# A change to a kernel

A Trainium2 kernel in Tile. Each change is traced through the code before it is run; then its result is given, and at the end why.

## The inputs

From the reference program:

~~~python
D_MODEL = 2048
BATCH = 1
SEQ = 256
DEPTH = 2
N_MIXERS = 2
N_MLA_LAYERS = (DEPTH + N_MIXERS - 1) // N_MIXERS
N_DIL_LAYERS = DEPTH // N_MIXERS
ROPE_THETA = 500000.0
NORM_EPS = 1e-6
ATTN_BLOCK = 128
MLA_HEADS = 16
MLA_Q_RANK = 512
MLA_KV_RANK = 512
MLA_NOPE = 128
MLA_ROPE = 64
MLA_V = 128
DIL_GROUPS = ((128, 1), (512, 4), (2048, 16))
DIL_HEADS = 16
DIL_HEAD_DIM = 128
DIL_ROT = DIL_HEAD_DIM // 4
FFN_HIDDEN = 5632
CONV_WIDTH = 3
kernel_name = "hybrid_mla_dilated_convffn"
_drawn_inputs = setup_inputs
def setup_inputs(seed: int = 0) -> dict:
    key = jax.random.key(seed)
    ks = iter(jax.random.split(key, 32))
    def w(shape, fan_in):
        return jax.random.normal(next(ks), shape, jnp.float32) * fan_in ** -0.5
    def gain(shape):
        return 1.0 + 0.01 * jax.random.normal(next(ks), shape, jnp.float32)
    NA, ND = N_MLA_LAYERS, N_DIL_LAYERS
    G = len(DIL_GROUPS)
    return {
        "x": jax.random.normal(next(ks), (BATCH, SEQ, D_MODEL), jnp.float32),
        "positions": jnp.broadcast_to(jnp.arange(SEQ, dtype=jnp.int32), (BATCH, SEQ)),
        "attn_norm": gain((DEPTH, D_MODEL)),
        "ffn_norm": gain((DEPTH, D_MODEL)),
        "final_norm": gain((D_MODEL,)),
        "mla_wq_a": w((NA, D_MODEL, MLA_Q_RANK), D_MODEL),
        "mla_q_norm": gain((NA, MLA_Q_RANK)),
        "mla_wq_b": w((NA, MLA_Q_RANK, MLA_HEADS * (MLA_NOPE + MLA_ROPE)), MLA_Q_RANK),
        "mla_wkv_a": w((NA, D_MODEL, MLA_KV_RANK + MLA_ROPE), D_MODEL),
        "mla_kv_norm": gain((NA, MLA_KV_RANK)),
        "mla_wkv_b": w((NA, MLA_KV_RANK, MLA_HEADS * (MLA_NOPE + MLA_V)), MLA_KV_RANK),
        "mla_wo": w((NA, MLA_HEADS * MLA_V, D_MODEL), MLA_HEADS * MLA_V),
        "dil_w_in": w((ND, D_MODEL, G * 3 * DIL_HEADS * DIL_HEAD_DIM), D_MODEL),
        "dil_wo": w((ND, DIL_HEADS * DIL_HEAD_DIM, D_MODEL), DIL_HEADS * DIL_HEAD_DIM),
        "ffn_w_up": w((DEPTH, D_MODEL, 2 * FFN_HIDDEN), D_MODEL),
        "ffn_conv_w": w((DEPTH, CONV_WIDTH, 2 * FFN_HIDDEN), CONV_WIDTH),
        "ffn_conv_b": 0.01 * jax.random.normal(next(ks), (DEPTH, 2 * FFN_HIDDEN), jnp.float32),
        "ffn_w_down": w((DEPTH, FFN_HIDDEN, D_MODEL), FFN_HIDDEN),
    }
def setup_inputs(seed=0):
    import zlib
    import numpy as np
    out = dict(_drawn_inputs(seed))
    spreads = {}
    factors = {'attn_norm': 8.0,
     'ffn_norm': 5.429,
     'final_norm': 5.878,
     'mla_q_norm': 8.0,
     'mla_kv_norm': 8.0,
     'ffn_conv_b': 5.536}
    for name, (base, spread) in spreads.items():
        noise = np.random.default_rng([zlib.crc32(name.encode()), seed]).standard_normal(out[name].shape)
        drawn = base * np.exp(spread * noise) if base else spread * noise
        out[name] = __import__('jax').numpy.asarray(drawn.astype(out[name].dtype))
    for name, factor in factors.items():
        out[name] = (out[name] * factor).astype(out[name].dtype)
    return out
~~~

## The kernel

This version passes the check below. Parts that the changes do not touch are left out, as marked.

~~~python
from contextlib import ExitStack
import numpy as np
import concourse.bass as bass
import concourse.tile as tile
from concourse import mybir
from concourse.bass import ts
F32 = mybir.dt.float32
F32R = mybir.dt.float32r
BF16 = mybir.dt.bfloat16
I32 = mybir.dt.int32
AF = mybir.ActivationFunctionType
ALU = mybir.AluOpType
PSUM = bass.MemoryType.PSUM
P = 128
T = 256
D = 2048
KC = D // P
EPS = 1e-6
THETA = 500000.0
RANK = 512
RC = RANK // P
HEADS = 16
WS = 1024
NG = 3
GROUPS = ((128, 1), (512, 4), (2048, 16))
FFN = 5632
FB = FFN // P
SEGS = ((0, 11), (11, 22), (22, 33), (33, 44))
HALF = 4 * P
AHEAD = 7
SEVEN = (15, 25, 35)
SINGLES = ((0, 1, 2, 3, 4, 5, 6, 11, 12, 13, 14), tuple(range(19, 25)), tuple(range(29, 35)), tuple(range(39, 44)))
FIRST = 12
PERIODS = ((0, 11, 12, 16, (20, 21, 22)), (11, 22, 23, 27, (31, 32, 33)), (22, 33, 34, 39, (38, 43)))
RATES = (0.85, 0.4, 0.6)
NEG = -1.0e30
G_ATTN, G_FFN, G_FIN, G_Q, G_KV, G_END = 0, 2 * KC, 4 * KC, 5 * KC, 5 * KC + RC, 5 * KC + 2 * RC
M_DIL = P + T
SWAP16 = [(i + 16) % 32 for i in range(32)]
def trunk_kernel(tc, x_d, pos_d, gain_d, conv_d, const_d, mask_d, wqa_d, wkva_d, wqb_d, wkvb_d, wo_d,
                 win_d, dwo_d, wup_d, wdn_d, out_d):
    nc = tc.nc
    with ExitStack() as ctx:
        const = ctx.enter_context(tc.tile_pool(name="const", bufs=1))
        resid = ctx.enter_context(tc.tile_pool(name="resid", bufs=1))
        wsp = ctx.enter_context(tc.tile_pool(name="wsp", bufs=5))
        act = ctx.enter_context(tc.tile_pool(name="act", bufs=16))
        tab = ctx.enter_context(tc.tile_pool(name="tab", bufs=1))
        work = ctx.enter_context(tc.tile_pool(name="work", bufs=4))
        small = ctx.enter_context(tc.tile_pool(name="small", bufs=4))
        hbm = ctx.enter_context(tc.tile_pool(name="hbm", bufs=1, space=bass.MemoryType.DRAM))
        pp = ctx.enter_context(tc.tile_pool(name="pp", bufs=4, space=PSUM))
        pss = ctx.enter_context(tc.tile_pool(name="pss", bufs=2, space=PSUM))
        pst = ctx.enter_context(tc.tile_pool(name="pst", bufs=1, space=PSUM))
        pso = ctx.enter_context(tc.tile_pool(name="pso", bufs=1, space=PSUM))
        ring = {}
        def load(src, n, tok=0):
            some_ahead()
            wide = ring["wide"]
            w = []
            for a in range(0, n, wide):
                m = min(n - a, wide)
                t = ring["pool"].tile([P, wide], F32, name="w", tag="w")
                nc.sync.dma_start(t[:, :m], src[:, a:a + m])
                w += [t[:, c:c + min(m - c, WS)] for c in range(0, m, WS)]
            parts = []
            for i, w in enumerate(w):
                m = w.shape[-1]
                wh = wsp.tile([P, WS], F32R, name="wh", tag="wh")
                wl = wsp.tile([P, WS], F32R, name="wl", tag="wl")
                if i * WS < tok:
                    state["split"] = nc.scalar.activation(wh[:, :m], w, AF.Copy)
                    nc.vector.tensor_sub(wl[:, :m], w, wh[:, :m].bitcast(F32))
                else:
                    for h, t in enumerate((wh, wl)):
                        src2 = w[:, h * WS // 2:(h + 1) * WS // 2].rearrange("p (k c) -> p k c", c=T)
                        t4 = t.rearrange("p (k s c) -> p k s c", s=2, c=T)
                        nc.scalar.activation(t4[:, :, 0, :], src2, AF.Copy)
                        nc.vector.tensor_sub(t4[:, :, 1, :], src2, t4[:, :, 0, :].bitcast(F32))
                parts.append((wh, wl))
            return parts
        def mm3(ps, ah, al, bh, bl, first, last):
            nc.tensor.matmul(ps, al, bh, start=first, stop=False)
            nc.tensor.matmul(ps, ah, bh, start=False, stop=False)
            nc.tensor.matmul(ps, ah, bl, start=False, stop=last)
        state = {"run": 0}
        def runs():
            state["run"] = 1 - state["run"]
            return (1 - state["run"], state["run"])
        def seeded(chunk, pool=pp, name="pp"):
            ps = pool.tile([P, 512], F32, name=name, tag=name)
            dst = ps.rearrange("p (s e a) -> p s e a", s=2, e=2)
            nc.scalar.activation(dst, chunk.unsqueeze(1).to_broadcast([P, 2, 2, P]), AF.Copy, scale=0.5)
            return ps
        def proj(w, xs, n, since=0, upto=None, ps=None, onto=False):
            if ps is None:
                ps = pp.tile([P, 512], F32, name="pp", tag="pp")
            ks = range(since, upto or n)
            order = runs()
            if since == 0:
                state["own", id(ps)] = None if onto else order[0]
            own = state["own", id(ps)]
            for i in order:
                for k in ks:
                    w_k = w[k * P // WS][i][:, k * P % WS:k * P % WS + P]
                    nc.tensor.matmul(ps[:, i * T:], w_k, xs[k][:, :(2 - i) * T], start=(k == 0 and i == own),
                                     stop=(k == n - 1), skip_group_check=(i != own))
            return ps
        def load_tok2(srcs, q):
            some_ahead()
            w = ring["pool"].tile([P, D], F32, name="w", tag="w")
# ... lines 112 to 115 left out
            for h in range(2):
                wh = wsp.tile([P, WS], F32R, name="wh", tag="wh")
                wl = wsp.tile([P, WS], F32R, name="wl", tag="wl")
# ... lines 119 to 124 left out
        def proj_tok2(w, pss_, xs, q):
            for k4, (wh, wl) in enumerate(w):
                k = 4 * q + k4
                for tt, ps in enumerate(pss_):
                    xh, xl = xs[k][:, ts(tt, P)], xs[k][:, T + tt * P:T + (tt + 1) * P]
                    nc.tensor.matmul(ps, xh, wh, start=k == 0, stop=False)
                    nc.tensor.matmul(ps, xl, wh, start=False, stop=False)
                    nc.tensor.matmul(ps, xh, wl, start=False, stop=k == KC - 1)
        def proj_short(w, xs, n, off):
            ps = pp.tile([P, 512], F32, name="pp", tag="pp")
            for k in range(n):
                a = off + k * P
                wh, wl = (t[:, a % WS:a % WS + P] for t in w[a // WS])
                mm3(ps[:, :T], wh, wl, xs[k][:, :T], xs[k][:, T:], k == 0, k == n - 1)
            return ps[:, :T]
        def proj_tok_short(pieces, xs, tt):
            ps = pp.tile([P, 512], F32, name="pp", tag="pp")
            n = 4 * len(pieces)
            for k in range(n):
                w = pieces[k // 4][k % 4 // 2][:, k % 2 * 2 * T:(k % 2 + 1) * 2 * T]
                mm3(ps[:, :T], xs[k][:, ts(tt, P)], xs[k][:, T + tt * P:T + (tt + 1) * P],
                    w[:, :T], w[:, T:], k == 0, k == n - 1)
            return ps[:, :T]
        pending = []
        steps = []
        ahead = []
        made = {}
        state["credit"] = state["rate"] = 0.0
        def half_of(layer, rows, j):
            if layer == 1:
                return rows if j is None else rows[:, j * WS:(j + 1) * WS]
            if j is None:
                return rows.rearrange("p (k c) -> p k c", c=P)
            return rows.rearrange("p (k j c) -> j p k c", j=2, c=P)[j]
        def plan_sums(layer, fours):
            copies, adds = [], []
            for fb0 in fours:
                t = {i: hbm.tile([4, P, WS], F32, name=f"t{i}_{layer}_{fb0}") for i in (1, 2, 3, 4)}
# ... lines 163 to 171 left out
                    last = (t[4][f], t[2][f])
                adds.append(last)
            late = 6
            for n in range(len(copies) + late):
                ahead.append((copies[n] if n < len(copies) else None, adds[n - late] if n >= late else None))
        def some_ahead():
            state["credit"] += state["rate"]
            while state["credit"] >= 1 and ahead:
                state["credit"] -= 1
                c, a = ahead.pop(0)
                made_by = []
                if c:
                    made_by.append(nc.gpsimd.dma_start(*c))
                if a:
                    made_by.append(nc.gpsimd.dma_start(*a, accum_op=ALU.add, max_dma_last_dim=WS))
                for i in made_by:
                    tc.add_manual_dep(i.ins, state["split"].ins.name, mybir.DependencyInfo(
                        mybir.DependencyClass.Sync, mybir.DependencyReason.SCHED_ONLY), reason="pace")
        def nothing():
            pass
        def together(*fs):
            return lambda: [f() for f in fs]
        def flush():
            while pending:
                e, ps = pending.pop(0)
                e(ps)
        def unit(project, evacuate):
            ps = project()
            if steps:
                steps.pop(0)()
            flush()
            pending.append((evacuate, ps))
        def joined(ps):
            t = work.tile([P, T], F32, name="lo", tag="lo", bufs=2)
            nc.scalar.activation(t, ps[:, T:], AF.Copy)
            u = work.tile([P, T], F32, name="sum", tag="tmp")
            nc.vector.tensor_add(u, ps[:, :T], t)
            return u
        ones = const.tile([P, 1], F32, name="ones")
        nc.vector.memset(ones, 1.0)
        gains = const.tile([P, G_END], F32, name="gains")
        xq = [resid.tile([P, 4 * T], F32, name=f"x{q}", tag=f"x{q}") for q in range(4)]
        xt = [xq[k // 4][:, ts(k % 4, T)] for k in range(KC)]
        def load_x(k, n, queue=nc.sync):
            queue.dma_start(xq[k // 4][:, k % 4 * T:(k % 4 + n) * T], x_d[:, k * T:(k + n) * T])
        zero = work.tile([P, T], F32, name="zero", tag="lo", bufs=2)
        nc.vector.memset(zero, 0.0)
        zero = zero.bitcast(BF16)
        idle = pss.tile([P, 512], F32, name="idle", tag="ps")
        def busy(n):
            for _ in range(n):
                nc.tensor.matmul(idle, zero[:, :P], zero, start=True, stop=True)
        busy(9)
        load_x(0, 1, nc.scalar)
        nc.scalar.dma_start(gains, gain_d)
        warm = const.tile([P, 1], F32, name="warm")
        nc.scalar.activation(warm, ones, AF.Copy)
        cst = const.tile([P, 4 + P], F32, name="cst")
        ident = cst[:, 4:4 + P]
        negh = const.tile([P, 2], F32, name="negh")
        nc.gpsimd.memset(negh, -0.5)
        xs = [None] * KC
        dil_rope = []
        def squares(src, i, name, adder=nc.vector):
            if i == 0:
                acc = small.tile([P, T], F32, name="acc", tag="acc", bufs=1)
                state[name] = acc
                nc.scalar.activation(acc, src, AF.Square)
            else:
                sq = small.tile([P, T], F32, name="sq", tag="sq", bufs=1)
                nc.scalar.activation(sq, src, AF.Square)
                adder.tensor_add(state[name], state[name], sq)
        def split(dst, src, gcol):
            nc.scalar.activation(dst[0], src, AF.Copy, scale=gcol)
            nc.vector.scalar_tensor_tensor(dst[1], src, gcol, dst[0].bitcast(F32),
                                           op0=ALU.mult, op1=ALU.subtract)
        def chunk_ready(k, goff, paired=False, sq=True):
            x = resid.tile([P, 2 * T], F32R, name=f"xs{k}", tag=f"xs{k}")
            dst, src = (x[:, :T], x[:, T:]), xt[k]
            if paired:
                dst = tuple(d.rearrange("p (e a) -> p e a", e=2) for d in dst)
                src = src.rearrange("p (a e) -> p e a", e=2)
            split(dst, src, gains[:, goff + k:goff + k + 1])
            if sq:
                squares(xt[k], k, "x")
            xs[k] = x
        def sumsq(name, paired=False, last=None):
            acc = state[name]
            acc = acc.rearrange("p (a e) -> p e a", e=2) if paired else acc.rearrange("p (e a) -> p e a", e=2)
            ps = pso.tile([P, 512], F32, name="po", tag="po")
            for tt in range(2):
                nc.tensor.matmul(ps[:, tt:tt + 1], acc[:, tt, :], ones, start=True, stop=last is None)
                if last is not None:
                    nc.tensor.matmul(ps[:, tt:tt + 1], last[:, ts(tt, P)], ones, start=False, stop=True)
            return ps[:, 0:2]
        def spread(col, name, pool):
            ps = pso.tile([P, 512], F32, name="po", tag="po")
            for tt in range(2):
                nc.tensor.matmul(ps[:, ts(tt, P)], col[:, tt:tt + 1].to_broadcast([P, P]), ident,
                                 start=True, stop=True)
            if pool is None:
                return ps[:, :T]
            t = pool.tile([P, T], F32, name=name, tag=name)
            nc.vector.tensor_copy(t, ps[:, :T])
            return t
        def rstd_x(paired=False, last=None):
            ps = sumsq("x", paired, last)
            ms = small.tile([P, 2], F32, name="ms", tag="ms")
            nc.vector.tensor_scalar(ms, ps, 1.0 / D, EPS, op0=ALU.mult, op1=ALU.add)
            r = small.tile([P, 2], F32, name="rcol", tag="rcol")
            nc.gpsimd.tensor_tensor(r, ms, negh, op=ALU.pow)
            return r
        def rstd_rank(name, rcol):
            ps = sumsq(name)
            r2 = small.tile([P, 2], F32, name="r2", tag="r2")
            nc.vector.tensor_mul(r2, rcol, rcol)
            ms = small.tile([P, 2], F32, name="ms", tag="ms")
            nc.vector.scalar_tensor_tensor(ms, ps, 1.0 / RANK, r2, op0=ALU.mult, op1=ALU.mult)
            nc.vector.tensor_scalar(ms, ms, EPS, None, op0=ALU.add)
            s = small.tile([P, 2], F32, name="s2", tag="s2")
            nc.gpsimd.tensor_tensor(s, ms, negh, op=ALU.pow)
            nc.vector.tensor_mul(s, s, rcol)
            return s
        def softmax(p, ps, mask, scale):
            mx = small.tile([P, 1], F32, name="mx", tag="mx")
            nc.vector.tensor_tensor_reduce(out=p, in0=ps, in1=mask, scale=scale, scalar=-3.0e38,
                                           op0=ALU.add, op1=ALU.max, accum_out=mx)
            nm = small.tile([P, 1], F32, name="nm", tag="nm")
            nc.vector.tensor_scalar(nm, mx, -1.0, None, op0=ALU.mult)
            sm = small.tile([P, 1], F32, name="sm", tag="sm")
            nc.scalar.activation(p, p, AF.Exp, bias=nm, accum_out=sm)
            rs = small.tile([P, 1], F32, name="rs", tag="rs")
            nc.vector.reciprocal(rs, sm)
            nc.vector.tensor_scalar(p, p, rs, None, op0=ALU.mult)
        def transpose_p(blocks, dst):
            for a in range(0, len(blocks), 4):
                part = blocks[a:a + 4]
                ps = pst.tile([P, 512], F32, name="pt", tag="pt")
                for i, b in enumerate(part):
                    nc.tensor.transpose(ps[:, ts(i, P)], b, ident)
                n = len(part) * P
                nc.scalar.activation(dst[:, a * P:a * P + n], ps[:, :n], AF.Copy)
        def split_to(dst, src):
            n = src.shape[-1]
            nc.scalar.activation(dst[:, :n], src, AF.Copy)
            nc.vector.tensor_sub(dst[:, n:], src, dst[:, :n].bitcast(F32))
        def split_act(ps):
            o = act.tile([P, 2 * T], F32R, name="a", tag="a")
            split_to(o, ps)
            return o
        def tokens(k, paired=False):
            return xt[k].rearrange("p (a e) -> p e a" if paired else "p (e a) -> p e a", e=2)
        def add_residual(k, ps):
            for a in (ps[:, :T], ps[:, T:]):
                nc.vector.tensor_add(xt[k], xt[k], a)
        def keep_residual(k, ps, paired=False):
            t = work.tile([P, T], F32, name="lo", tag="lo", bufs=2)
            nc.scalar.activation(t, ps[:, T:], AF.Copy)
            hi, lo = (a.rearrange("p (e a) -> p e a", e=2) for a in (ps[:, :T], t))
            nc.vector.tensor_add(tokens(k, paired), hi, lo)
        def out_proj(w_d, os, goff, onto=False, then=None):
            def bank(b):
                return seeded(tokens(b, True)) if onto else None
            def finish(b, ps):
                if onto:
                    keep_residual(b, ps, True)
                else:
                    add_residual(b, ps)
                chunk_ready(b, goff)
            flush()
            steps[:] = [s for s in steps if s is not nothing]
            early = []
            while steps:
                steps.pop(0)()
                if steps:
                    steps.pop(0)()
                b = len(early)
                w = load(w_d[b], D, tok=D)
                early.append((w, proj(w, os, KC, upto=HEADS - 2, ps=bank(b), onto=onto)))
            for b, (w, ps) in enumerate(early):
                proj(w, os, KC, since=HEADS - 2, ps=ps)
                finish(b, ps)
            if then:
                steps.append(then)
            for b in range(len(early), KC):
                w = load(w_d[b], D, tok=D)
                ps = bank(b)
                unit(lambda: proj(w, os, KC, ps=ps, onto=onto), lambda ps, b=b: finish(b, ps))
            flush()
        def rope_tables(fcol, rows, name, pos, pool):
            a = work.tile([P, T], F32, name="ang", tag="tmp")
            n = work.tile([P, T], F32, name="nrot", tag="tmp")
# ... lines 364 to 376 left out
            c = pool.tile([P, T], F32, name="c" + name, tag="c" + name)
            s = pool.tile([P, T], F32, name="s" + name, tag="s" + name)
# ... lines 379 to 384 left out
        def rope(dst, ps, ctab, stab, rows):
            sh = work.tile([P, T], F32, name="sh", tag="tmp")
            r = slice(0, rows)
            nc.vector.tensor_mul(dst, ps, ctab)
            nc.vector.stream_shuffle(sh[r], ps[r], SWAP16)
            nc.vector.tensor_mul(sh[r], sh[r], stab[r])
            nc.vector.tensor_add(dst[r], dst[r], sh[r])
        def mla():
            mask = lat.tile([P, P + T], F32, name="mask")
            def keep_rank(name, b, res, ps):
                t = work.tile([P, T], F32, name="lo", tag="lo", bufs=2)
                nc.scalar.activation(t, ps[:, T:], AF.Copy)
                a = lat.tile([P, T], F32, name=f"rank{b}", tag=f"rank{b}")
                nc.vector.tensor_add(a, ps[:, :T], t)
                squares(a, b, name)
                res.append(a)
            st = {}
            def x_col():
                st["r"] = rstd_x()
            def x_spread():
                st["rb"] = spread(st["r"], "rb", tab)
            def rank_col(name):
                st[name] = rstd_rank(name, st["r"])
            def normed(name, raw, goff):
                s_b = spread(st[name], name, None)
                st[name + "n"] = []
                for b, a in enumerate(raw):
                    nc.vector.tensor_mul(a, a, s_b)
                    h = lat.tile([P, 2 * T], F32R, name=f"{name}h{b}")
                    split((h[:, :T], h[:, T:]), a, gains[:, goff + b:goff + b + 1])
                    st[name + "n"].append(h)
            pos_f = lat.tile([P, T], F32, name="pos_f")
            heads_of = lat.tile([P, 2], F32, name="heads_of")
            for i in range(2):
                for e in range(2):
                    nc.gpsimd.memset(heads_of[64 * i:64 * i + 64, e:e + 1], float(i == e))
            def latent_tables():
                pos_i = work.tile([P, T], I32, name="pos_i", tag="tmp")
                nc.sync.dma_start(pos_i, pos_d.partition_broadcast(P))
                nc.vector.tensor_copy(pos_f, pos_i)
                st["m"] = rope_tables(0, P, "m", pos_f.rearrange("p (e a) -> p e a", e=2), lat)
            def dilated_tables():
                dil_rope.extend(rope_tables(1, 32, "d", pos_f.rearrange("p (a e) -> p e a", e=2), tab))
            qa, ckv = [], []
            banks = [pp.tile([P, 512], F32, name="pp", tag="pp") for _ in range(RC)]
            late = 5
            for k in range(KC):
                n = 1 if k < 4 else 2
                if k % 4 == 0:
                    w = ring["pool"].tile([P, D], F32, name="w", tag="w")
                if k % 2 == 0:
                    wh = wsp.tile([P, WS], F32R, name="wh", tag="wh")
                    wl = wsp.tile([P, WS], F32R, name="wl", tag="wl")
                c = k % 2 * RANK
                if k % n == 0:
                    a = k % 4 * RANK
                    nc.sync.dma_start(w[:, a:a + n * RANK], wqa_d[k // 4][:, a:a + n * RANK])
                    if k > 0:
                        load_x(k, n)
                if k == 0:
                    chunk_ready(k, G_ATTN, sq=False)
                m = min(n, 2) * RANK
                if k % min(n, 2) == 0:
                    a = k % 4 * RANK
                    nc.scalar.activation(wh[:, c:c + m], w[:, a:a + m], AF.Copy)
                    nc.vector.tensor_sub(wl[:, c:c + m], w[:, a:a + m], wh[:, c:c + m].bitcast(F32))
                if k > 0:
                    chunk_ready(k, G_ATTN, sq=False)
                order = runs()
                for i in order:
                    for b in range(RC):
                        cb = c + b * P
                        nc.tensor.matmul(banks[b][:, i * T:], (wh, wl)[i][:, cb:cb + P], xs[k][:, :(2 - i) * T],
                                         start=(k == 0 and i == 0), stop=(k == KC - 1), skip_group_check=(i == 1))
                if k >= late:
                    squares(xt[k - late], k - late, "x", nc.gpsimd)
            for k in range(KC - late, KC):
                squares(xt[k], k, "x", nc.gpsimd)
            for b in range(RC):
                keep_rank("sq", b, qa, banks[b])
            nc.sync.dma_start(cst, const_d)
            nc.sync.dma_start(mask, mask_d[:, :M_DIL])
            steps.extend([nothing, together(x_col, lambda: rank_col("sq")),
                          together(x_spread, lambda: normed("sq", qa, G_Q)), latent_tables])
            for b in range(RC):
                w = load(wkva_d[b], D, tok=D)
                ps = pss.tile([P, 512], F32, name="ps", tag="ps") if b == 0 else None
                unit(lambda: proj(w, xs, KC, ps=ps), lambda ps, b=b: keep_rank("skv", b, ckv, ps))
            kpe = lat.tile([P, T], F32, name="kpe")
            kpes = lat.tile([P, 2 * T], F32R, name="kpes")
            def keep_kpe(ps):
                ps = joined(ps)
                nc.vector.tensor_mul(ps, ps, st["rb"])
                rope(kpe, ps, *st["m"], P)
                split_to(kpes, kpe)
            w = load(wkva_d[RC], D, tok=D)
            flush()
            steps.append(lambda: rank_col("skv"))
            unit(lambda: proj(w, xs, KC), keep_kpe)
            state["rate"] = RATES[0]
            steps.append(lambda: normed("skv", ckv, G_KV))
            scale = float((128 + 64) ** -0.5)
            os = []
            spare = {"k1": [0, 1, 2, 3], "q1": [4, 5, 6, 7], "v0": [8, 9], "pt0": [10, 11], "qps": [12, 13, 14, 15]}
            def split_tile(what):
                i = spare[what].pop(0)
                spare[what].append(i)
                return resid.tile([P, 2 * T], F32R, name=what, tag=f"xs{i}")
            def project(j):
                wq = load(wqb_d[j], 3 * RC * P, tok=D)
                wkv = load(wkvb_d[j], 4 * RC * P, tok=WS)
                h = {}
                def keep_q(e, ps):
                    q0 = att.tile([P, P], F32, name="q0", tag="q0", bufs=4)
                    nc.scalar.activation(q0, ps[:, :P], AF.Copy)
                    q1 = split_tile("q1")[:, :T]
                    split_to(q1, ps[:, P:])
                    h["q", e] = (q0, q1)
                def keep_qpe(ps):
                    qp = att.tile([P, T], F32, name="qp", tag="qp")
                    rope(qp, ps, *st["m"], P)
                    for e in range(2):
                        qp0 = att.tile([P, P], F32, name="qp0", tag="qp0", bufs=4)
                        nc.scalar.activation(qp0, qp[:, :P], AF.Copy, scale=heads_of[:, e:e + 1])
                        qps = split_tile("qps")[:, :T]
                        split((qps[:, :P], qps[:, P:]), qp[:, P:], heads_of[:, e:e + 1])
                        h["pe", e] = (qp0, qps)
                def keep_k(e, ps):
                    k0 = att.tile([P, P], F32, name="k0", tag="k0", bufs=4)
                    nc.scalar.activation(k0, ps[:, :P], AF.Copy)
                    k1 = split_tile("k1")
                    split_to(k1, ps)
                    h["k", e] = (k0, k1)
                def keep_v0(ps):
                    v0 = split_tile("v0")
                    split_to(v0, ps)
                    h["v0"] = v0
                def keep_v1(ps):
                    v1 = att.tile([P, T], F32, name="v1", tag="v1")
                    nc.scalar.activation(v1, ps, AF.Copy)
                    h["v1"] = v1
                for e in range(2):
                    unit(lambda: proj_short(wq, st["sqn"], RC, e * RC * P), lambda ps, e=e: keep_q(e, ps))
                unit(lambda: proj_short(wq, st["sqn"], RC, 2 * RC * P), keep_qpe)
                for e in range(2):
                    unit(lambda: proj_short(wkv, st["skvn"], RC, e * RC * P), lambda ps, e=e: keep_k(e, ps))
                unit(lambda: proj_tok_short(wkv[1:], st["skvn"], 0), keep_v0)
                unit(lambda: proj_tok_short(wkv[1:], st["skvn"], 1), keep_v1)
                return h
            def attend(h, e):
                def scores():
                    (q0, q1), (k0, k1), (qp0, qps) = h["q", e], h["k", e], h["pe", e]
                    p = att.tile([P, 3 * P], F32, name="p", tag="p")
                    ps0, ps1 = (pss.tile([P, 512], F32, name="ps", tag="ps") for _ in range(2))
                    mm3(ps1[:, :T], q1[:, :P], q1[:, P:], k1[:, :T], k1[:, T:], True, False)
                    mm3(ps1[:, :T], qps[:, :P], qps[:, P:], kpes[:, :T], kpes[:, T:], False, True)
                    nc.tensor.matmul(ps0[:, :P], q0, k0, start=True, stop=False)
                    nc.tensor.matmul(ps0[:, :P], qp0, kpe[:, :P], start=False, stop=True)
                    softmax(p[:, P:], ps1[:, :T], mask[:, P:], scale)
                    softmax(p[:, :P], ps0[:, :P], mask[:, :P], scale)
                    h["p", e] = p
                def turn():
                    p = h["p", e]
                    pt = pst.tile([P, 512], F32, name="pt", tag="pt")
                    for i in range(3):
                        nc.tensor.transpose(pt[:, ts(i, P)], p[:, ts(i, P)], ident)
                    pt0 = split_tile("pt0")
                    split_to(pt0, pt[:, :T])
                    pt1 = att.tile([P, P], F32, name="pt1", tag="pt1")
                    nc.scalar.activation(pt1, pt[:, T:T + P], AF.Copy)
                    h["pt", e] = (pt0, pt1)
                def values():
                    v0, v1, (pt0, pt1) = h["v0"], h["v1"], h["pt", e]
                    if e == 0:
                        po = pso.tile([P, 512], F32, name="po", tag="po")
                    else:
                        po = pst.tile([P, 512], F32, name="pt", tag="pt")
                    mm3(po[:, :T], v0[:, ts(e, P)], v0[:, T + e * P:T + (e + 1) * P], pt0[:, :T], pt0[:, T:],
                        True, False)
                    nc.tensor.matmul(po[:, P:T], v1[:, ts(e, P)], pt1, start=False, stop=True)
                    os.append(split_act(po[:, :T]))
                return scores, turn, values
            v = nothing
            for j in range(HEADS // 2):
                h = project(j)
                (s0, t0, v0), (s1, t1, v1) = attend(h, 0), attend(h, 1)
                if j < HEADS // 2 - 1:
                    steps.extend([s0, v, nothing, together(s1, t0), nothing, nothing, together(v0, t1)])
                    v = v1
                else:
                    steps.extend([together(v, s0), s1, t0, t1, v0, v1])
            out_proj(wo_d, os, G_FFN, then=dilated_tables)
        def dilated():
            masks = lat.tile([P, 2, 2 * T], F32, name="masks")
# ... lines 579 to 583 left out
            def col():
                tabs["r"] = rstd_x(paired=True)
            def tables():
                rb = spread(tabs["r"], "rb", tab)
                tabs["s"] = lat.tile([P, T], F32, name="sdr")
                nc.vector.tensor_mul(tabs["s"][0:32], s_d[0:32], rb[0:32])
                tabs["c"] = lat.tile([P, T], F32, name="cdr")
                nc.vector.tensor_copy(tabs["c"], rb)
                nc.vector.tensor_mul(tabs["c"][0:32], c_d[0:32], rb[0:32])
            steps.extend([col, tables])
            def project(j):
                h = {}
                def keep_qk(what, ps):
                    if what[1] == 0:
                        t = work.tile([P, T], F32, name="qk0", tag="tmp")
                    else:
                        t = att.tile([P, T], F32, name="qk", tag="qk", bufs=8)
                    rope(t, joined(ps), tabs["c"], tabs["s"], 32)
                    if what[1] == 0:
                        h[what] = att.tile([P, 2 * T], F32R, name="qks", tag="qks", bufs=4)
                        split_to(h[what], t)
                    else:
                        h[what] = t
# ... lines 607 to 609 left out
                def keep_v(g, pss_):
                    for tt, ps in enumerate(pss_):
                        col = tabs["r"][:, tt:tt + 1]
                        if g == 0:
                            v = att.tile([P, 4 * T], F32R, name="vs", tag="vs", bufs=2)
                            split((v[:, :2 * T], v[:, 2 * T:]), ps, col)
                        else:
                            v = att.tile([P, 2 * T], F32, name="v", tag="v", bufs=4)
                            nc.scalar.activation(v, ps, AF.Copy, scale=col)
                        values[g, tt] = v
                for g in range(NG):
                    base = (j * NG + g) * 6
                    for i, what in enumerate("qk"):
                        for e in range(2):
                            w = load(win_d[base + 2 * i + e], D, tok=D)
                            unit(lambda: proj(w, xs, KC), lambda ps, what=what, g=g, e=e: keep_qk((what, g, e), ps))
                    if j % 2 == 0:
                        srcs = [(win_d[b + 4], win_d[b + 5]) for b in (base, base + 6 * NG)]
                        pss_ = [pp.tile([P, 512], F32, name="pp", tag="pp") for _ in range(2)]
                        for q in range(4):
                            w = load_tok2(srcs, q)
                            def quarter():
                                proj_tok2(w, pss_, xs, q)
                                return pss_
                            unit(quarter, (lambda p, g=g: keep_v(g, p)) if q == 3 else (lambda p: None))
                return h
            def attend(h, e, c):
                def scores():
                    ss = [pss.tile([P, 512], F32, name="ps", tag="ps") for _ in range(2)]
                    q, k = h["q", 0, e], h["k", 0, e]
                    for t, s in enumerate(ss):
                        mm3(s[:, :T], q[:, ts(t, P)], q[:, ts(2 + t, P)], k[:, :T], k[:, T:], True, True)
                    for t, s in enumerate(ss):
                        for g in (1, 2):
                            nc.tensor.matmul(s[:, ts(g + 1, P)], h["q", g, e][:, ts(t, P)],
                                             h["k", g, e][:, ts(t, P)], start=True, stop=True)
                        p = att.tile([P, 2 * T], F32, name="p", tag="p", bufs=3)
                        softmax(p, s, masks[:, t, :], scale)
                        h["p", e, t] = p
                def turn(half):
                    if half == 0:
                        ps = pst.tile([P, 512], F32, name="pt", tag="pt")
                    elif e == 0:
                        ps = pso.tile([P, 512], F32, name="po", tag="po")
                    else:
                        ps = pss.tile([P, 512], F32, name="ps", tag="ps")
# ... lines 656 to 658 left out
                    if half == 0:
                        h["pt", e, 0] = att.tile([P, 8 * P], F32R, name="pts", tag="pts", bufs=1)
                        split_to(h["pt", e, 0], ps)
                    else:
                        h["pt", e, 1] = att.tile([P, 4 * P], F32, name="pT", tag="pT", bufs=1)
                        nc.scalar.activation(h["pt", e, 1], ps, AF.Copy)
                def values():
                    pts, pt = h["pt", e, 0], h["pt", e, 1]
                    po = pso.tile([P, 512], F32, name="po", tag="po")
                    def near(kb, first, last):
                        v = h["v"][0, kb]
                        mm3(po[:, :T], v[:, c:c + P], v[:, 2 * T + c:2 * T + c + P], pts[:, ts(kb, T)],
                            pts[:, ts(2 + kb, T)], first, last)
# ... lines 672 to 679 left out
            for j in range(HEADS // 2):
                h = project(j)
                (s0, ta0, tb0, v0), (s1, ta1, tb1, v1) = (attend(h, e, (j % 2 * 2 + e) * P) for e in range(2))
                steps.extend([s0, nothing, together(s1, ta0, tb0), nothing, together(v0, ta1, tb1), v1])
            state["rate"] = 0.0
            out_proj(dwo_d, os, G_FFN + KC, onto=True)
        def ffn(layer, goff, ready):
            gl = {}
            rb = {}
            convs = fpool.tile([P, FB * 2 * 4], F32, name="convs")
            nc.sync.dma_start(convs, conv_d[layer])
            upad = []
            for i in range(4):
                u = fpool.tile([P, T + 2], F32, name=f"upad{i}")
                nc.gpsimd.memset(u[:, 0:2], 0.0)
                upad.append(u)
            def col():
                rb["r"] = rstd_x()
                rb["n"] = small.tile([P, 2], F32, name="ms", tag="ms")
                nc.vector.tensor_scalar(rb["n"], rb["r"], -1.0, None, op0=ALU.mult)
            def wide():
                rb["b"] = spread(rb["r"], "rb", tab)
            def halves(kk):
                return (kk, kk + KC // 2) if layer == 1 else (2 * kk, 2 * kk + 1)
            forms = []
            def make_forms(kk):
                y = []
                for k in halves(kk):
                    t = work.tile([P, T], F32, name="y", tag="tmp")
                    nc.scalar.activation(t, xt[k], AF.Copy, scale=gains[:, goff + k:goff + k + 1])
                    y.append(t)
                a = act.tile([P, 2 * T], F32, name="a", tag="a")
                s1, s2, s3, s4 = (a[:, ts(i, P)] for i in range(4))
                nc.vector.tensor_sub(s1, y[1][:, P:], y[0][:, P:])
                nc.vector.tensor_add(s2, s1, y[0][:, :P])
                nc.vector.tensor_sub(s3, y[0][:, :P], y[0][:, P:])
                nc.vector.tensor_sub(s4, y[1][:, :P], s2)
                f = fpool.tile([P, 2 * HALF], F32R, name=f"forms{kk}")
                split_to(f, a)
                forms.append(f)
            steps.extend([col, wide])
            for kk in range(KC // 2):
                steps.extend([lambda kk=kk: make_forms(kk)] + [nothing] * (kk % 2 if layer else 0))
            def stationary(name, kk):
                if name[0] == "s":
                    a = (int(name[1]) - 1) * P
                    return forms[kk][:, a:a + P], forms[kk][:, HALF + a:HALF + a + P]
                x, a = xs[halves(kk)[int(name[2]) - 1]], (int(name[1]) - 1) * P
                return x[:, a:a + P], x[:, T + a:T + a + P]
            products = {1: ("a11", (0, 0)), 2: ("a12", (0, 1)), 3: ("s4", (1, 1)), 4: ("a22", 4), 5: ("s1", 1),
                        6: ("s2", 2), 7: ("s3", 3)}
            def seven_ahead(fb0):
                t = made[layer, fb0]
# ... lines 733 to 735 left out
                def product(i, q):
                    name, what = products[i]
                    if q == 0:
                        ps[i] = pss.tile([P, 512], F32, name="ps", tag="ps")
# ... lines 740 to 743 left out
                    for b in range(4 // n):
                        w = ring["pool"].tile([P, wide], F32, name="w", tag="w")
# ... lines 746 to 763 left out
                    for h, w5 in enumerate(tiles):
                        wh = wsp.tile([P, WS], F32R, name="wh", tag="wh")
                        wl = wsp.tile([P, WS], F32R, name="wl", tag="wl")
# ... lines 767 to 779 left out
                def settle():
                    while sums:
                        sums.pop(0)()
                def scaled(o, r, j):
                    nc.scalar.activation(o, o, AF.Copy, scale=rb[r][:, j:j + 1])
                def use(i):
                    p = ps[i]
                    if i == 1:
                        a = fpool.tile([P, 2 * HALF], F32, name="t13", tag="t13")
                        b = fpool.tile([P, 2 * HALF], F32, name="t24", tag="t24")
# ... lines 790 to 813 left out
                def turn(f):
                    pool, name = ((pst, "pt"), (pso, "po"))[f % 2]
                    pt = pool.tile([P, 512], F32, name=name, tag=name)
                    for h in range(2):
                        for tt in range(2):
                            nc.tensor.transpose(pt[:, ts(2 * h + tt, P)], u[tt + 1, h + 1][:, ts(f, P)], ident)
                    for h in range(2):
                        conv(fb0 + f, h, pt[:, ts(h, T)], False)
# ... lines 822 to 826 left out
            def seven_here(fb0):
                ps = {}
                products = {1: ("a11", 0, 0), 2: ("a12", 0, 1), 5: ("s1", 1, 0), 7: ("s3", 1, 1), 6: ("s2", 2, 0),
                            4: ("a22", 2, 1)}
                def product(i, name, kk, wh, wl):
                    xh, xl = stationary(name, kk)
                    nc.tensor.matmul(ps[i], xh, wh, start=(kk == 0), stop=False)
                    nc.tensor.matmul(ps[i], xl, wh, start=False, stop=False)
                    nc.tensor.matmul(ps[i], xh, wl, start=False, stop=(kk == KC // 2 - 1))
                def pair():
                    wh = wsp.tile([P, WS], F32R, name="wh", tag="wh")
                    wl = wsp.tile([P, WS], F32R, name="wl", tag="wl")
                    return wh, wl
                raw = {}
                def first(kk):
                    if kk == 0:
                        for i, (pool, name) in zip(products, ((pss, "ps"), (pss, "ps"), (pst, "pt"), (pso, "po"), (pp, "pp"),
                                                              (pp, "pp"))):
                            ps[i] = pool.tile([P, 512], F32, name=name, tag=name)
                    w = ring["pool"].tile([P, D], F32, name="w", tag="w")
# ... lines 847 to 852 left out
                    t13 = fpool.tile([P, 2 * HALF], F32, name="t13", tag="t13")
                    t24 = fpool.tile([P, 2 * HALF], F32, name="t24", tag="t24")
# ... lines 855 to 862 left out
                def second(kk):
                    w5, t1, t4, t24 = raw[0]
                    dh, dl = pair()
                    nc.vector.tensor_add(t4[:, 0], w5[:, 1, 1], t1[:, 0])
                    nc.vector.tensor_add(t4[:, 1], t4[:, 0], w5[:, 0, 1])
                    nc.scalar.activation(dh, t24, AF.Copy)
                    nc.vector.tensor_sub(dl, t24, dh.bitcast(F32))
                    some([None, None, (dh, dl)], kk, (6, 4))
                def some(pieces, kk, numbers):
                    for i in numbers:
                        name, piece, h = products[i]
                        product(i, name, kk, *(t[:, ts(h, HALF)] for t in pieces[piece]))
                u = {}
                def sums():
                    a = fpool.tile([P, 2 * HALF], F32, name="t13", tag="t13")
                    b = fpool.tile([P, 2 * HALF], F32, name="t24", tag="t24")
# ... lines 879 to 888 left out
                def third(q):
                    if q == 0:
                        ps[3] = pss.tile([P, 512], F32, name="ps", tag="ps")
                    w = ring["pool"].tile([P, D], F32, name="w", tag="w")
# ... lines 893 to 904 left out
                def last_sum():
                    nc.vector.tensor_sub(u[1, 2], ps[3], u[1, 2])
                    nc.scalar.activation(u[1, 2], u[1, 2], AF.Copy, scale=rb["r"][:, 0:1])
                def turn(f):
                    pool, name = ((pst, "pt"), (pso, "po"))[f % 2]
                    pt = pool.tile([P, 512], F32, name=name, tag=name)
                    for h in range(2):
                        for t in range(2):
                            nc.tensor.transpose(pt[:, ts(2 * h + t, P)], u[t + 1, h + 1][:, ts(f, P)], ident)
                    for h in range(2):
                        conv(fb0 + f, h, pt[:, ts(h, T)], False)
                return ([lambda kk=kk, f=f: f(kk) for kk in range(KC // 2) for f in (first, second)], sums, [lambda q=q: third(q) for q in range(2)],
                        last_sum, [lambda f=f: turn(f) for f in range(4)])
            def conv(fb, i, u, padded):
                cw = (fb * 2 + i) * 4
                c = fpool.tile([P, T], F32, name="cv", tag="cv", bufs=4)
# ... lines 921 to 931 left out
            def keep(fb, i, ps):
                u = upad[(fb * 2 + i) % 4]
                nc.vector.tensor_mul(u[:, 2:], joined(ps), rb["b"])
                conv(fb, i, u, True)
            slots = []
            def slot():
                if slots:
                    for move in slots.pop(0):
                        move()
                        state["run"] = 0
            def up(fb):
                for i in range(2):
                    w = load(wup_d[layer, fb * 2 + i], D, tok=D)
                    unit(lambda: proj(w, xs, KC), lambda ps, i=i: keep(fb, i, ps))
                    slot()
            def down(a, b, lastly=False):
                def finish(c, ps):
                    keep_residual(c, ps)
                    if lastly:
                        ready(c)
                gs, n = [gl[f] for f in range(a, b)], b - a
                c = 0
                if lastly:
                    early = []
                    late = (1, 2)[layer]
                    for c in range(2 + layer):
                        w = load(wdn_d[layer, c, :, a * P:b * P], n * P, tok=D)
                        ps = seeded(tokens(c), *((pss, "ps") if layer == 1 and c < 2 else (pp, "pp")))
                        early.append((w, proj(w, gs, n, upto=n - late, ps=ps, onto=True)))
                    for c, (w, ps) in enumerate(early):
                        finish(c, proj(w, gs, n, since=n - late, ps=ps))
                    c = len(early)
                ps = seeded(tokens(c))
                for c in range(c, KC):
                    w = load(wdn_d[layer, c, :, a * P:b * P], n * P, tok=D)
                    unit(lambda: proj(w, gs, n, ps=ps, onto=True), lambda ps, c=c: finish(c, ps))
                    if c < KC - 1:
                        ps = seeded(tokens(c + 1))
                    slot()
            def put(rows, at, *moves):
                rows[at].extend(moves)
            def deal(moves, rows, counts):
                for row, n in zip(rows, counts):
                    row.extend(moves[:n])
                    del moves[:n]
            if layer == 0:
                slots = [[] for _ in range(2 * len(SINGLES[0]))]
                m, settle, turns = seven_ahead(AHEAD)
                for at in (2, 3, 4, 5, 6, 7, 9, 10, 11, 11, 12, 13, 13, 14):
                    put(slots, at, m.pop(0))
                put(slots, 15, settle)
                deal(turns, slots[16:], (1, 1, 1, 1))
                for n, singles in enumerate(SINGLES):
# ... lines 985 to 988 left out
                    if n < len(SEVEN):
# ... lines 990 to 992 left out
                        sums()
                        steps.extend([nothing, *thirds, last_sum, nothing, nothing, together(*turns[:2]), nothing,
                                      together(*turns[2:])])
                flush()
                state["rate"] = RATES[1]
# ... lines 998 to 1003 left out
            for s, (a, b, one, two, singles) in enumerate(PERIODS):
# ... lines 1005 to 1008 left out
                else:
                    put(ups[s - 1], 0, m.pop(0))
                    put(ups[s - 1], 1, m.pop(0))
                    deal(m, ups[s - 1][4:], (2, 2))
                    deal(m, downs[s], (2, 2, 2, 2))
                if two:
                    m, settle2, turns2 = seven_ahead(two)
                    put(downs[s], 4, settle, m.pop(0))
                    put(downs[s], 5, m.pop(0))
                    deal(turns, downs[s][6:], (2, 0, 2))
                    deal(m, downs[s][8:], (1, 1, 2, 2, 2, 2, 2))
# ... lines 1020 to 1038 left out
        def final(c):
            if c < KC - 1:
                squares(xt[c], c, "x")
            else:
                state["last"] = small.tile([P, T], F32, name="last", tag="sq", bufs=1)
                nc.scalar.activation(state["last"], xt[c], AF.Square)
            nc.scalar.activation(xt[c], xt[c], AF.Copy, scale=gains[:, G_FIN + c:G_FIN + c + 1])
        with tc.tile_pool(name="wst0", bufs=3) as wst:
            ring.update(pool=wst, wide=D)
            with tc.tile_pool(name="lat0", bufs=1) as lat, tc.tile_pool(name="att0", bufs=2) as att:
                mla()
            with tc.tile_pool(name="ffn0", bufs=1) as fpool:
                ffn(0, G_FFN, lambda c: chunk_ready(c, G_ATTN + KC, paired=True))
            state["rate"] = RATES[2]
            with tc.tile_pool(name="lat1", bufs=1) as lat, tc.tile_pool(name="att1", bufs=2) as att:
                dilated()
        with tc.tile_pool(name="wst1", bufs=6) as wst, tc.tile_pool(name="ffn1", bufs=1) as fpool:
            ring.update(pool=wst, wide=WS)
            ffn(1, G_FFN + KC, final)
        zero = work.tile([P, T], F32, name="zero", tag="lo", bufs=2)
        nc.vector.memset(zero, 0.0)
        zero = zero.bitcast(BF16)
        idle = pss.tile([P, 512], F32, name="idle", tag="ps")
# ... lines 1062 to 1071 left out
def _blocks(w):
    K, N = w.shape
    return w.reshape(K // P, P, N // P, P).transpose(2, 1, 0, 3).reshape(N // P, P, K)
def _layout(i):
# ... lines 1076 to 1083 left out
    wqa = i["mla_wq_a"][0].reshape(4, 4, P, RANK).transpose(0, 2, 1, 3).reshape(4, P, D)
    wkva = i["mla_wkv_a"][0]
    pe = wkva[:, RANK:][:, perm]
    wkva = _blocks(np.concatenate([wkva[:, :RANK], pe, pe], axis=1))
    wqb = i["mla_wq_b"][0].reshape(RANK, HEADS, 192)
    nope = wqb[:, :, :P].reshape(RC, P, HEADS // 2, 2, P)
# ... lines 1090 to 1117 left out
    return dict(x=x, pos=i["positions"][0], gain=gain, conv=conv, const=const, mask=mask,
                wqa=wqa, wkva=wkva, wqb=wqb, wkvb=wkvb, wo=_blocks(i["mla_wo"][0]),
                win=win, dwo=_blocks(i["dil_wo"][0]), wup=wup, wdn=wdn)
def kernel(**inputs):
# ... lines 1122 to 1125 left out
    for name, a in _layout({k: np.asarray(v) for k, v in inputs.items()}).items():
        a = np.ascontiguousarray(a)
        arrays[f"in_{name}"] = a
        args.append(nc.dram_tensor(f"in_{name}", a.shape, mybir.dt.from_np(a.dtype), kind="ExternalInput").ap())
    args.append(nc.dram_tensor("out_y", (P, KC * T), F32, kind="ExternalOutput").ap())
# ... lines 1131 to 1136 left out
~~~

## The check

Each version is built for the chip and then run in the instruction-level simulator with its race detector on. The run must end, and the outputs must be finite and agree with the reference within bounds. A version can fail by a data race, a semaphore race, a deadlock, NaN or inf, wrong values, a read of memory that it has not written, or a refusal by the build. The simulator fills memory that was never written with NaN and refuses most reads of bytes that still belong to an earlier tile. Tile gives a tile its slot at its first write; tiles of one tag take their slots in the order in which the code first writes them, while other ready work may be reordered; a deadlock over slots is found when the kernel is built. The race detector takes semaphore waits and drains, with what follows from them, as order. Queue order serves between TensorE's matmuls and transposes, except in the row-tile case below; on another engine it does not order a compute instruction's write after an earlier compute instruction's read, whatever the distance. It also counts as data races, when nothing orders them, two engines on one PSUM bank and 32-partition quadrant, reads included; two matmuls from different row tiles of one tiling mode into one bank and quadrant; and two Pool instructions in which different Q7 cores both read or both write the same 16 partitions, the cores being counted from each operand's start partition. A wait on an engine's compute instruction covers its earlier compute instructions. Most reads of SBUF or PSUM bytes last written under another tensor's name are refused, padding included.

## Change 1, to the kernel above

~~~diff
--- before.py
+++ after.py
@@ -458,16 +458,17 @@
                                          start=(k == 0 and i == 0), stop=(k == KC - 1), skip_group_check=(i == 1))
                 if k >= late:
                     squares(xt[k - late], k - late, "x", nc.gpsimd)
-            for k in range(KC - late, KC):
-                squares(xt[k], k, "x", nc.gpsimd)
+            wkva = [load(wkva_d[0], D, tok=D)]
             for b in range(RC):
                 keep_rank("sq", b, qa, banks[b])
+            for k in range(KC - late, KC):
+                squares(xt[k], k, "x")
             nc.sync.dma_start(cst, const_d)
             nc.sync.dma_start(mask, mask_d[:, :M_DIL])
-            steps.extend([nothing, together(x_col, lambda: rank_col("sq")),
-                          together(x_spread, lambda: normed("sq", qa, G_Q)), latent_tables])
+            steps.extend([nothing, x_col, together(x_spread, lambda: rank_col("sq")),
+                          together(lambda: normed("sq", qa, G_Q), latent_tables)])
             for b in range(RC):
-                w = load(wkva_d[b], D, tok=D)
+                w = wkva.pop() if wkva else load(wkva_d[b], D, tok=D)
                 ps = pss.tile([P, 512], F32, name="ps", tag="ps") if b == 0 else None
                 unit(lambda: proj(w, xs, KC, ps=ps), lambda ps, b=b: keep_rank("skv", b, ckv, ps))
             kpe = lat.tile([P, T], F32, name="kpe")
~~~

### Trace

1. The hunk, all in `mla`.
   - The tail squares of `xt[11..15]` move below the four `keep_rank("sq", ...)` calls, and their adder goes from `nc.gpsimd` to `nc.vector`. This touches `small` tags `acc` and `sq`, both with `bufs=1`.
   - `load(wkva_d[0])` moves above `keep_rank`, touching ring tag `w` and `wsp` tags `wh` and `wl`.
   - The steps are redealt: `x_col`, then `x_spread` with `rank_col("sq")`, then `normed` with `latent_tables`. This touches tags `po`, `ms`, `rcol`, `r2` and `s2`.
   - The loop takes `wkva.pop()` on its first trip.

2. Load. The ring has 3 `w` slots at `wide=D`, and the k loop uses four tiles (k = 0, 4, 8, 12). The fifth `w` waits for the k = 0 tile, which only the splits read. `load` makes two `wh` and two `wl` of five; earlier ones are freed by the k-loop matmuls, all of which can run. At b=0 `wkva` holds one entry and `pop()` returns its parts; at b=1..3 it is empty and `load` runs as before. The name `wkva` inside `mla` clashes with nothing printed. `state["rate"]` is 0.0, so `some_ahead` issues nothing. No block arises here.

3. Operands of the new adder. `adder.tensor_add(state[name], state[name], sq)` is F32 in SBUF over 128 partitions for all operands, legal on the Vector engine. The running sum passes from Pool (k up to 10) to Vector (k from 11) through one tile, and Tile tracks that dependency.

4. Slot order of `acc` in the old code. `squares(xt[0], 0, "x")` makes the x sum. `keep_rank("sq", 0, ...)` calls `squares(a, 0, "sq")`, which makes a second tile in the only slot, while `x_col` reads the x sum later in the code. The release of a tile depends on all its accessors, so the second tile's first write waits for `sumsq("x")`. There, every square of x was already traced ahead, and `sumsq("x")` needs only the x sum, `ones` and a `po` bank. Other ready work may be reordered, so that matmul goes ahead and the slot frees.

5. Slot order of `acc` and `sq` in the new code, by hand. The last in-loop call at k=15 is `squares(xt[10], 10, "x")`. Then:
   - `keep_rank("sq", 0)`: Square writes the second `acc`, call it A2. It waits for release of the x sum, A1.
   - `keep_rank("sq", 1)`: Square writes a `sq` tile, S1, and then `tensor_add(state["sq"], state["sq"], sq)` reads A2 and S1.
   - `keep_rank("sq", 2)` and `keep_rank("sq", 3)`: tiles S2 and S3, likewise.
   - `squares(xt[11], 11, "x")`: Square writes tile S4, then adds into A1. The calls for xt[12..15] take S5 to S8.

6. Can A1 be released before A2's first write? Its accessors now include the adds of S4..S8 and `sumsq("x")`. The add for k=11 needs S4, and S4 shares one slot with S1, S2 and S3, which are first written earlier.
   S1 can take its slot after the k=10 add, but its release needs the add into A2. That add needs A2 written, and A2 needs A1 released. The chain is A2 first write → A1 release → add of S4 → S4 slot → S1..S3 release → add into A2 → A2 first write. This closes on itself.

7. Could reordering escape it? S4 would have to be first written before S1, but tiles of one tag are first written in code order. `sq` and `acc` both carry explicit `bufs=1`, so no second slot exists. The names differ in `state`, but `tag="acc"` is literal for every name, so `"x"` and `"sq"` share the slot. The adder's engine plays no part: the cycle is one of slots, on any engine.

8. Correction to a possible objection: A1 might be thought dead once A2 is made. Step 4 rules that out, since the old code also reads A1 in `sumsq("x")` after making A2, and gets right values only if the release waits for that read.

9. Redealt steps. The unit at b=1 pops `x_col`, then flushes `keep_rank("skv", 0)`, which makes a third `acc` before `rank_col("sq")` at b=2 reads A2. The new tile waits for `sumsq("sq")`, which needs A2 and `po` but no skv square. `rank0` likewise waits for `normed("sq")`, which does not need skv data. `st["r"]` is set by `x_col` before `x_spread` and `rank_col`, and `st["sq"]` before `normed`. `st["m"]` and `st["rb"]` exist before `keep_kpe`. This part alone adds no cycle.

10. Weighing. The cycle of step 6 holds on every schedule and needs only printed lines. It stands before any value is computed, since slots are settled when the kernel is built. No competing race or wrong value was found. The forecast is a slot deadlock found by the build, between `acc` and `sq`.

Verdict before the run: it deadlocks (chance of passing: 3 in 100).

### Result

The version deadlocked.

~~~text
DeadlockException: Deadlock detected!
Tile acc_445 (needed by I-446, InstActivation from kernel.py::239) is waiting for a slot of tag 'acc' (without tag= or offset=, a tile's tag is its name) of pool 'small' (bufs=1); all of that tag's slots are held by acc_257.
Tile sq_458 (needed by I-459, InstActivation from kernel.py::242) is waiting for a slot of tag 'sq' (without tag= or offset=, a tile's tag is its name) of pool 'small' (bufs=1); all of that tag's slots are held by sq_451.
Tile rank0_570 (needed by I-571, InstTensorTensor from kernel.py::398) is waiting for a slot of tag 'rank0' (without tag= or offset=, a tile's tag is its name) of pool 'lat0' (bufs=1); all of that tag's slots are held by rank0_443.
Tile rank1_635 (needed by I-636, InstTensorTensor from kernel.py::398) is waiting for a slot of tag 'rank1' (without tag= or offset=, a tile's tag is its name) of pool 'lat0' (bufs=1); all of that tag's slots are held by rank1_449.
Tile lo_722 (needed by I-723, InstActivation from kernel.py::396) is waiting for a slot of tag 'lo' (without tag= or offset=, a tile's tag is its name) of pool 'work' (bufs=2); all of that tag's slots are held by lo_568, lo_633.
Tile wh_983 (needed by I-985, InstActivation from kernel.py::72) is waiting for a slot of tag 'wh' (without tag= or offset=, a tile's tag is its name) of pool 'wsp' (bufs=5); all of that tag's slots are held by wh_794, wh_798, wh_805, wh_809, wh_979.
Tile w_1228 (needed by I-1229, InstDMACopy from kernel.py::64) is waiting for a slot of tag 'w' (without tag= or offset=, a tile's tag is its name) of pool 'wst0' (bufs=3); all of that tag's slots are held by w_1217, w_977, w_988.
If the tiles on a line above must be live at the same time, raise bufs= for their tag or give some of them another tag.
  line 1132, in kernel: with tile.TileContext(nc) as tc:
~~~

## Trying a fix

Step 6 found this fault. acc_445 is its A2, held off by acc_257 (A1); sq_458 is S4, held off by sq_451 (S1). The rank, lo, wh and w lines follow. The repair tried here evacuates the banks first but squares qa only after the x tail.

~~~diff
--- before.py
+++ after.py
@@ -392,10 +392,11 @@
         def mla():
             mask = lat.tile([P, P + T], F32, name="mask")
-            def keep_rank(name, b, res, ps):
+            def keep_rank(name, b, res, ps, sq=True):
                 t = work.tile([P, T], F32, name="lo", tag="lo", bufs=2)
                 nc.scalar.activation(t, ps[:, T:], AF.Copy)
                 a = lat.tile([P, T], F32, name=f"rank{b}", tag=f"rank{b}")
                 nc.vector.tensor_add(a, ps[:, :T], t)
-                squares(a, b, name)
+                if sq:
+                    squares(a, b, name)
                 res.append(a)
             st = {}
@@ -461,7 +462,9 @@
             wkva = [load(wkva_d[0], D, tok=D)]
             for b in range(RC):
-                keep_rank("sq", b, qa, banks[b])
+                keep_rank("sq", b, qa, banks[b], sq=False)
             for k in range(KC - late, KC):
                 squares(xt[k], k, "x")
+            for b in range(RC):
+                squares(qa[b], b, "sq")
             nc.sync.dma_start(cst, const_d)
             nc.sync.dma_start(mask, mask_d[:, :M_DIL])
~~~

All sq tiles of the x tail now come before those of qa, so A1 needs only its adds and sumsq("x"), and A2 can follow. No tile or byte is added. The early load, the bank evacuation and the Vector adder stay. The risk is the redealt steps: normed("sq") is now traced after two skv evacuations, which hold both lo slots, but it needs neither lo nor sq. No second cycle shows. Chance of passing: 90 in 100.

The patched version passed the check.

The run confirms that keeping the `qa` squares behind the x tail opens the ring, with `bufs=1` on both tags; the patched version was not run on a chip. The text before the patch says "sq_458 is S4"; it is S2, the square of b = 2, which follows S1 in code order. The patch cures the fault for the check. It gives up only the place of the `qa` squares ahead of the x tail.

## Why change 1 failed

The rule is Tile's: tiles of one tag are first written in code order, and a slot frees only when its tile's accessors are done. In the kernel before the change the same `bufs=1` lines were safe, because every square of x stood before `keep_rank`, so the x sum owed no further `sq` tile when the second `acc` was opened.

On a chip. The build stops while the instructions are being ordered, so no program exists and nothing reaches a chip.

The trace in hindsight. Steps 5 to 7 decided it: one `acc` slot, one `sq` slot, and first writes in code order.

Step 2 is false in "The fifth `w` waits for the k = 0 tile". With three slots, the fourth tile (k = 12) takes that slot, and the fifth waits for the k = 4 tile. Its conclusion about the ring is unaffected.

Step 9's redealt steps stay in the patched version, which passed with `bufs=1` on `acc` and `sq`, so the result bears out that they add no cycle there.

To carry over. When a use of a tile is moved past code that opens a later tile which needs the same slot, list what the old tile still owes before its release, and check whether any of it waits on the new tile, directly or through a slot of another tag that the new tile's users take earlier in code order.
